# A change to a kernel

A Trainium2 kernel in Tile. Each change is traced through the code before it is run; then its result is given, and at the end why.

## The inputs

From the reference program:

~~~python
D_MODEL = 1024
BATCH = 1
SEQ = 1024
DEPTH = 1
N_META = 16
GRID_W = 64
M_HEADS = 4
M_DV = 256
M_DK = 128
M_INNER = M_HEADS * M_DV
M_CONV = 3
M_CHUNK = 64
NA_HEADS = 8
NA_DH = 64
NA_INNER = NA_HEADS * NA_DH
NA_WIN_H_MAX = 8
NA_WIN_W = 16
NA_SEG_W = NA_WIN_W
NA_REGION_W = 2 * NA_WIN_W
N_BRANCH = 2
D_FF = 4 * D_MODEL
EPS = 1e-6
NEG_LOG_GATE = -1e9
OFF_MX = 0
OFF_MO = OFF_MX + M_INNER
OFF_MG = OFF_MO + M_INNER
OFF_Q = OFF_MG + 4 * M_HEADS
OFF_K = OFF_Q + NA_INNER
OFF_V = OFF_K + NA_INNER
OFF_G = OFF_V + NA_INNER
D_IN_PROJ = OFF_G + N_BRANCH * D_MODEL
kernel_name = "hybrid_mlstm_natten_block"
_first_inputs = setup_inputs
_narrow_inputs = setup_inputs
~~~

The reference program's inputs, by name, type and shape:

~~~text
x: float32 [1, 1024, 1024]
meta_tokens: float32 [16, 1024]
norm1_g: float32 [1024]
w_in: float32 [1024, 5648]
mlstm_conv_w: float32 [3, 1, 1024]
mlstm_conv_b: float32 [1024]
mlstm_wq: float32 [4, 256, 128]
mlstm_wk: float32 [4, 256, 128]
mlstm_gate_b: float32 [4, 4]
mlstm_norm_g: float32 [4, 256]
mlstm_skip: float32 [1024]
na_q_norm_g: float32 [64]
na_k_norm_g: float32 [64]
na_rpb: float32 [8, 15, 31]
na_meta_bias: float32 [8, 16]
w_branch_a: float32 [1024, 1024]
w_branch_b: float32 [512, 1024]
w_out: float32 [1024, 1024]
norm2_g: float32 [1024]
w_ff1: float32 [1024, 4096]
w_ff2: float32 [4096, 1024]
~~~

## The kernel

This version passes the check below. Parts that the changes do not touch are left out, as marked.

~~~python
from collections import deque
from contextlib import ExitStack
import numpy as np
import concourse.bass as bass
import concourse.tile as tile
from concourse import mybir
F32 = mybir.dt.float32
F32R = mybir.dt.float32r
AF = mybir.ActivationFunctionType
OP = mybir.AluOpType
PSUM = bass.MemoryType.PSUM
DRAM = bass.MemoryType.DRAM
D = 1024
S = 1024
NM = 16
L = S + NM
KC = 8
EPS = 1e-6
BIG = 1e30
NB3 = ((0, 256), (256, 384), (640, 400))
NB2 = ((NM, 512), (NM + 512, 512))
REG0 = (0, 8, 24, 32)
NSLOT = 44
FILL = (
# ... lines 25 to 34 left out
GS, GL = 6, 8
KB, FF = 2, 9
D2 = 2
NP_ = 2
AH1, AH2, NE1, NE2, ZH, BULK = 5, 2, 1, 5, 11, 3.0
TCARGS = dict(schedule_with_timeline_sim=True)
C_G1, C_G2, C_CW, C_CB, C_NG, C_SK, C_GQ, C_GK, C_GB, NCOL = 0, 8, 16, 40, 48, 56, 64, 65, 66, 67
K_ID, K_ON, K_CM, NCON = 0, 128, 256, 288
class Filler:
    def __init__(self):
        self.jobs = deque()
        self.done = set()
        self.debt = 0.0
        self.left = 0.0
        self.weight = 0.0
    def add(self, name, gen, cost):
        self.jobs.append((name, gen))
        self.left += cost
    def plan(self, weight):
        self.weight = weight
    def _step(self):
        name, gen = self.jobs[0]
        try:
            c = next(gen)
        except StopIteration:
            self.jobs.popleft()
            self.done.add(name)
            return 0.0
        self.left -= c
        return c
    def fill(self, us):
        self.debt += us
        while self.debt > 0 and self.jobs:
            self.debt -= self._step()
        if not self.jobs:
            self.debt = 0.0
    def share(self, w):
        us = self.left * min(1.0, w / max(self.weight, 1e-9))
        self.weight -= w
        self.fill(us)
    def need(self, name):
        while name not in self.done:
            self._step()
        self.debt = min(self.debt, 0.0)
class Load:
    def __init__(self):
        self.t = {"V": 0.0, "S": 0.0, "G": 0.0, "P": 0.0}
    def add(self, kind, ns):
        if kind == "P":
            self.t["P"] += ns
        else:
            self.t[kind] = max(self.t[kind], self.t["P"]) + ns
    def pick(self, options):
        return min(options, key=lambda o: max(self.t[o[0]], self.t["P"]) + o[1])
class Eng:
    FAST = ("tensor_copy", "tensor_scalar", "memset")
    def __init__(self, eng, kind, load):
        self._e, self._k, self._l = eng, kind, load
    def __getattr__(self, name):
        fn = getattr(self._e, name)
# ... lines 95 to 112 left out
class Weights:
    def __init__(self, nc, slot, raw, ahead, hi, lo):
        self.nc, self.slot, self.raw, self.ahead = nc, slot, raw, ahead
        self.hi, self.lo = hi, lo
        self.srcs = []
        self.raws = {}
        self.parts = {}
        self.n_dma = 0
        self.n_split = 0
    def add(self, src, n):
        self.srcs.append((src, n))
        return len(self.srcs) - 1
    def load_to(self, i):
        while self.n_dma <= min(i, len(self.srcs) - 1):
            src, n = self.srcs[self.n_dma]
            t = self.raw(f"wr{self.n_dma}")
            dst = t[:, 0:n * src.shape[-1]]
            if n > 1:
                dst = dst.rearrange("p (a b) -> p a b", a=n)
            self.nc.sync.dma_start(dst, src)
            self.raws[self.n_dma] = (t, n * src.shape[-1])
            self.n_dma += 1
    def split_to(self, i):
        while self.n_split <= min(i, len(self.srcs) - 1):
            j = self.n_split
            self.load_to(j + self.ahead)
            t, w = self.raws.pop(j)
            h = self.slot(f"wh{j}", F32R)
            l = self.slot(f"wl{j}", F32R)
            self.hi(h[:, 0:w], t[:, 0:w])
            self.lo(l[:, 0:w], t[:, 0:w], h[:, 0:w], 0.5)
            self.parts[j] = (h, l)
            self.n_split += 1
    def get(self, i, ahead=1):
        self.split_to(i + ahead)
        return self.parts.pop(i)
def build(tc, A, taps=None):
    nc = tc.nc
    taps = taps or {}
    load = Load()
    V, SC, GP, PE = (Eng(e, k, load) for e, k in ((nc.vector, "V"), (nc.scalar, "S"), (nc.gpsimd, "G"), (nc.tensor, "P")))
    dma = nc.sync.dma_start
    ctx = ExitStack()
    def tap(name, ap):
        if name in taps:
            dma(taps[name], ap)
    cp = ctx.enter_context(tc.tile_pool(name="const", bufs=1))
    sp = ctx.enter_context(tc.tile_pool(name="slots", bufs=NSLOT))
    psg = ctx.enter_context(tc.tile_pool(name="psg", bufs=2, space=PSUM))
    psx = ctx.enter_context(tc.tile_pool(name="psx", bufs=6, space=PSUM))
    dp = ctx.enter_context(tc.tile_pool(name="scratch", bufs=1, space=DRAM))
    qp = ctx.enter_context(tc.tile_pool(name="tiny", bufs=8))
    def slot(name, dt=F32):
        return sp.tile([128, L], dt, name=name, tag="S")
    def bank(name="x"):
        return psx.tile([128, 512], F32, name=name, tag="x")
    def gbank(name="g"):
        return psg.tile([128, 512], F32, name=name, tag="g")
    def tiny(n=1, name="tn"):
        return qp.tile([128, 8], F32, name=name, tag="tiny")[:, 0:n]
    def free(ap):
        n = 1
        for d in ap.shape[1:]:
            n *= d
        return n
    def copy(out, src, psum=False):
        n = free(out)
        k = load.pick([("V", 65 + n * (1.1 if psum else 0.55)), ("S", 90 + n * 0.85)])[0]
        if k == "V":
            V.tensor_copy(out, src)
        else:
            SC.copy(out, src)
    def either(n, bulk):
        return V if load.pick([("V", 65 + n * 1.15), ("G", (100 + n * 2.3) * bulk)])[0] == "V" else GP
    def rest(out, src, part, bulk=1.0):
        either(free(out), bulk).tensor_sub(out, src, part.bitcast(F32))
    def mm3(out, ah, al, bh, bl, first, last):
        PE.matmul(out, ah, bh, start=first, stop=False)
        PE.matmul(out, ah, bl, start=False, stop=False)
        PE.matmul(out, al, bh, start=False, stop=last)
    cols = cp.tile([128, NCOL], F32, name="cols")
    con = cp.tile([128, NCON], F32, name="con")
# ... lines 195 to 198 left out
    def load_x(t):
        if t == 0:
            dma(xt[0][NM:128, 0:D], A["x"][0:128 - NM, :])
            dma(xt[0][0:NM, 0:D], A["meta"])
        else:
            dma(xt[t][0:rows[t], 0:D], A["x"][t * 128 - NM:t * 128 - NM + rows[t], :])
# ... lines 205 to 211 left out
    ones_r = cp.tile([128, 128], F32R, name="ones_r")
    SC.copy(ones_r, con[:, K_ON:K_ON + 128])
    eps_t = cp.tile([128, 1], F32, name="eps")
    V.memset(eps_t, EPS)
    warm = cp.tile([128, 1], F32, name="warm")
    SC.activation(warm, eps_t, AF.Sqrt)
    def col(i):
        return cols[:, i:i + 1]
    F = Filler()
    W = Weights(nc, slot, slot, 1, copy, rest)
    def wcol(src, c0, kc, width=128):
        return W.add(src[:, c0:c0 + width].rearrange("(k p) c -> p k c", p=128), kc)
    def rstd(out, ss, n, p=128):
        m = ss.shape[-1]
        v = tiny(m, "rv")[0:p]
        a = tiny(m, "ra")[0:p]
        r = tiny(m, "rr")[0:p]
        V.tensor_scalar(v, ss, 1.0 / n, EPS, OP.mult, OP.add)
        SC.activation(a, v, AF.Sqrt)
        V.reciprocal(r, a)
        V.tensor_tensor(a, r, r, OP.mult)
        V.tensor_tensor(a, a, v, OP.mult)
        V.tensor_scalar(a, a, -0.5, 1.5, OP.mult, OP.add)
        V.tensor_tensor(out, r, a, OP.mult)
    w_in = A["w_in"]
    OFF_MO, OFF_MG, OFF_Q, OFF_K, OFF_V, OFF_G = 1024, 2048, 2064, 2576, 3088, 3600
# ... lines 238 to 260 left out
    ss = cp.tile([128, 16], F32, name="ss1")
    rs = cp.tile([128, 16], F32, name="rs1")
    junk = slot("junk")
    def norm1(t):
        p = rows[t]
        x_, s_, r_ = xt[t][0:p, 0:D], ss[0:p, t:t + 1], rs[0:p, t:t + 1]
        SC.activation(junk[0:p, 0:D], x_, AF.Square, accum_out=s_)
        rstd(r_, s_, D, p)
        V.tensor_scalar(x_, x_, r_, None, OP.mult)
    def transpose_group(ts):
        o = slice(ts[0] * 128, ts[-1] * 128 + rows[ts[-1]])
        n = o.stop - o.start
        for k in range(KC):
            pt = bank("pt")
            for t in ts:
                c = t * 128 - o.start
                PE.transpose(pt[:, c:c + rows[t]], xt[t][0:rows[t], k * 128:(k + 1) * 128], ident[0:rows[t], 0:rows[t]])
            g = col(C_G1 + k)
            SC.activation(xh[k][:, o], pt[:, 0:n], AF.Identity, scale=g)
            V.scalar_tensor_tensor(xl[k][:, o], pt[:, 0:n], g, xh[k][:, o].bitcast(F32), OP.mult, OP.subtract)
# ... lines 281 to 292 left out
    for src, dst in ((0, 0), (4, 64), (8, 32), (12, 96)):
        src, dst = slice(src, src + 4), slice(dst, dst + 4)
# ... lines 295 to 297 left out
    def gemm_block(wh, wl, n0, n, ks=KC, act=(xh, xl), off=0):
        ps = gbank()[:, 0:n]
        m = slice(n0 - off, n0 - off + n)
        for k in range(ks):
            c = slice(k * 128, (k + 1) * 128)
            mm3(ps, wh[:, c], wl[:, c], act[0][k][:, m], act[1][k][:, m], k == 0, k == ks - 1)
            yield 3 * n * 0.000422
        return ps
    def gemm_in(wi, blocks, evac, ks=KC, act=(xh, xl), off=0, ahead=1):
        wh, wl = W.get(wi, ahead)
        for b, (n0, n) in enumerate(blocks):
            ps = yield from gemm_block(wh, wl, n0, n, ks, act, off)
            evac(b, n0, n, ps)
    def run(gen):
        while True:
            try:
                next(gen)
            except StopIteration as e:
                return e.value
    xm = {}
    def job_xm(j):
        xm[j] = slot(f"xm{j}")
        yield from gemm_in(w_mx[j], NB3, lambda b, n0, n, ps: copy(xm[j][:, n0:n0 + n], ps, True))
    tmo = {}
    def job_mo(j):
        tmo[j] = slot(f"tmo{j}")
        yield from gemm_in(w_mo[j], NB2, lambda b, n0, n, ps: SC.activation(
            tmo[j][:, n0 - NM:n0 - NM + n], ps, AF.Tanh, scale=0.5))
    msp = ExitStack()
    mp = msp.enter_context(tc.tile_pool(name="m", bufs=2))
    masks = mp.tile([128, 256], F32, name="masks", bufs=1)
    R = 36
# ... lines 330 to 337 left out
        ts = ((2, 3, 4), (5, 6, 7, 8), ())[b]
# ... lines 339 to 349 left out
    tm = mp.tile([128, 8, 4, 2, 4], F32, name="tm", bufs=1)
    kam = mp.tile([NM, 4], F32, name="kam", bufs=1)
    decb = mp.tile([128, 8, 8], F32, name="decb", bufs=1)
    rowd = dp.tile([8, S], F32, name="rowd")
    decd = dp.tile([8, 8], F32, name="decd")
    yad = dp.tile([8, 128, S], F32, name="yad")
    def gate_math():
# ... lines 357 to 359 left out
        ch = lambda t, p=slice(0, R): t[p, NM:L].rearrange("p (c t) -> p c t", t=128)
# ... lines 361 to 379 left out
        sc = mp.tile([R, 4, 8], F32, name="gsc", bufs=1)
# ... lines 381 to 396 left out
        dm = mp.tile([R, 1], F32, name="dm", bufs=1)
# ... lines 398 to 417 left out
    LI, WI, KA, GI = 0, 1, 2, 3
    def conv(u, e):
        j = 2 * u + e
        x_, c_ = xm[j], slot(f"xc{j}")
        SC.activation(c_, x_, AF.Identity, scale=col(C_CW + 8 + j), bias=col(C_CB + j))
        V.scalar_tensor_tensor(c_[:, 1:L], x_[:, 0:L - 1], col(C_CW + j), c_[:, 1:L], OP.mult, OP.add)
        V.scalar_tensor_tensor(c_[:, 0:L - 1], x_[:, 1:L], col(C_CW + 16 + j), c_[:, 0:L - 1], OP.mult, OP.add)
        t_ = slot(f"xt{j}")
        SC.activation(t_, c_, AF.Tanh, scale=0.5)
        V.scalar_tensor_tensor(c_, t_, 1.0, c_, OP.add, OP.mult)
        sx[j] = c_
    def conv_split(u, e):
        j = 2 * u + e
        h_, l_ = slot(f"xch{j}", F32R), slot(f"xcl{j}", F32R)
        copy(h_, sx[j])
        rest(l_, sx[j], h_)
        xcs[u, e] = h_, l_
    va = lambda t: t.rearrange("p (c e) -> p c e", c=4)
    xcs = {}
    def head_a(u, after_conv=lambda: None):
        wr = mp.tile([128, 4, 128], F32, name="wqkr", tag="wqkr", bufs=1)
# ... lines 439 to 447 left out
        wqk = mp.tile([128, 1024], F32R, name="wqk", tag="wqk", bufs=1)
# ... lines 449 to 453 left out
        vm = mp.tile([NM, 2, 260], F32R, name="vmm", tag="vmm", bufs=1)
# ... lines 455 to 495 left out
    def head_b(u, xc, wv, vh, vl, vm, qk_):
        qh, ql, kf = qk_
        kh, kl = slot(f"kh{u}", F32R), slot(f"kl{u}", F32R)
# ... lines 499 to 506 left out
        kt = mp.tile([128, 1024], F32, name="kt", tag="kt", bufs=1)
# ... lines 508 to 515 left out
        kmh = mp.tile([NM, 128], F32R, name="kmh", tag="kmh", bufs=1)
        kml = mp.tile([NM, 128], F32R, name="kml", tag="kml", bufs=1)
# ... lines 518 to 545 left out
        def kw(d, c):
            h_ = mp.tile([128, 128], F32R, name="kwh", tag=f"kwh{d}")
            l_ = mp.tile([128, 128], F32R, name="kwl", tag=f"kwl{d}")
            s = tm[:, c, KA, d, u:u + 1]
            src = kt[:, c * 128:(c + 1) * 128]
            SC.activation(h_, src, AF.Copy, scale=s)
            V.scalar_tensor_tensor(l_, src, s, h_.bitcast(F32), OP.mult, OP.subtract)
            return h_, l_
        def state(d, cprev, ps, c):
            c_ = mp.tile([128, 260], F32, name="C", tag=f"C{d}")
            if cprev is None:
                V.tensor_copy(c_[:, 0:258], ps[:, 0:258])
            else:
                V.scalar_tensor_tensor(c_[:, 0:258], cprev[:, 0:258], decb[:, d * 4 + u, c:c + 1], ps[:, 0:258],
                                       OP.mult, OP.add)
            h_ = mp.tile([128, 260], F32R, name="Ch", tag=f"Ch{d}")
            l_ = mp.tile([128, 260], F32R, name="Cl", tag=f"Cl{d}")
            copy(h_[:, 0:258], c_[:, 0:258])
            rest(l_[:, 0:258], c_[:, 0:258], h_[:, 0:258], 1.0)
            return c_, h_, l_
# ... lines 566 to 569 left out
        C = [state(0, None, pu, 0), None]
        kws = [kw(0, 0), kw(1, 7)]
        seen = [False] * 8
        ssh = mp.tile([128, 8], F32, name="ssh", tag="ssh")
        rsh = mp.tile([128, 8], F32, name="rsh", tag="rsh")
        def finish(cs):
            for c in cs:
                jk = mp.tile([128, 256], F32, name="jk", tag="jk", bufs=1)
                SC.activation(jk, hv[c // 4][:, c % 4], AF.Square, accum_out=ssh[:, c:c + 1])
            for c in (cs[0], cs[2]):
                rstd(rsh[:, c:c + 2], ssh[:, c:c + 2], 256)
            for c in cs:
                V.tensor_scalar(hv[c // 4][:, c % 4], hv[c // 4][:, c % 4], rsh[:, c:c + 1], None, OP.mult)
        def finish2(cs):
            for e in range(2):
                j = 2 * u + e
                pt = bank("pt")
                for i, c in enumerate(cs):
                    PE.transpose(pt[:, i * 128:(i + 1) * 128], hv[c // 4][:, c % 4, e * 128:(e + 1) * 128], ident)
                for i in (0, 2):
                    n0 = cs[i] * 128
                    o = ya[j][:, n0:n0 + 256]
                    V.scalar_tensor_tensor(o, pt[:, i * 128:i * 128 + 256], col(C_NG + j), o, OP.mult, OP.add)
                    V.scalar_tensor_tensor(o, tmo[j][:, n0:n0 + 256], 1.0, o, OP.add, OP.mult)
        for i in range(8):
# ... lines 595 to 619 left out
            for d in range(2):
                n_ = mp.tile([128, 258], F32, name="nn", tag=f"nn{d}")
# ... lines 622 to 664 left out
        def end():
            finish2((0, 1, 6, 7))
            for j in (2 * u, 2 * u + 1):
                dma(yad[j], ya[j])
                tap(f"ya{j}", ya.pop(j))
        return end
    rpbd = dp.tile([4, 16, 8, 480], F32, name="rpbd")
    mbias = cp.tile([128, 8, NM], F32, name="mbias")
# ... lines 673 to 685 left out
    NAT = {}
    def job_na(u):
        qf = slot(f"nqf{u}")
        yield from gemm_in(w_q[u], NB2, lambda b, n0, n, ps: copy(qf[:, n0 - NM:n0 - NM + n], ps, True),
                           ahead=1)
        kf = slot(f"nkf{u}")
        yield from gemm_in(w_k[u], NB3, lambda b, n0, n, ps: copy(kf[:, n0:n0 + n], ps, True),
                           ahead=1)
        NAT[u] = (qf, kf)
    def split_v(ps, out):
        src = ps.rearrange("p (b h c) -> p b h c", h=2, c=64)
        out = out.rearrange("p (b e c) -> p b e c", e=4, c=64)
        hi = out[:, :, 0:4:3, :]
        copy(hi, src, True)
        V.tensor_sub(out[:, :, 1:3, :], src, hi.bitcast(F32))
# ... lines 701 to 719 left out
        SC.activation(sk, sk, AF.Ln, scale=1.0 / 64, bias=eps_t)
        GP.tensor_copy(sq[:, S:L], sk[:, 0:NM])
        SC.activation(sq, sq, AF.Exp, scale=-0.5)
        SC.activation(sk, sk, AF.Exp, scale=-0.5)
        for _ in range(6):
# ... lines 725 to 728 left out
        for h_ in range(2):
# ... lines 730 to 748 left out
    LOC, MET = (NM, 0), (0, 384)
    tiles = [(u, s_, h_) for u in range(4) for s_ in range(4) for h_ in range(2)]
    vreg, smat, pts, vmeta, kreg = {}, {}, {}, {}, {}
    def s0(i):
        u, s_, h_ = tiles[i]
        qs, k2, kl, vf = NAT[u]
        if h_ == 0:
            kreg[u, s_] = NP.tile([128, 2, 544], F32R, name="kreg", tag="kreg", bufs=KB)
# ... lines 757 to 783 left out
    def s1(i):
        P = PT_[i % NP_]
# ... lines 786 to 800 left out
    def s2(i):
        u, s_, h_ = tiles[i]
        vf = NAT[u][-1]
        if i % 8 == 0:
            vt = NP.tile([128, 128], F32, name="vt")
# ... lines 806 to 810 left out
            vm = NP.tile([128, 256], F32R, name="vm", tag="vm", bufs=2)
# ... lines 812 to 814 left out
        if h_ == 0:
# ... lines 816 to 820 left out
            v_ = NP.tile([128, 1024], F32R, name="vreg", tag="vreg", bufs=2)
            split_v(pv, v_)
            vreg[u, s_] = v_
        P = PT_[i % NP_]
# ... lines 825 to 836 left out
    def two(t, c, d):
        return t[:, 0:1024].rearrange("p (b q) -> p b q", q=128)[:, c:c + d + 1:d, :]
    def s3(i):
        u, s_, h_ = tiles[i]
# ... lines 841 to 858 left out
        lo_ = NP.tile([128, 256], F32, name="plo", tag="plo", bufs=2)
# ... lines 860 to 866 left out
    GE = 16 * 0.65
    GX = 24 * 1040 * 0.000422
    gated = dp.tile([8, 128, S], F32, name="gated")
    ga = {}
    def job_gb(j):
        g_ = slot(f"gb{j}")
        yield from gemm_in(w_gb[j], NB2, lambda b, n0, n, ps: SC.activation(
            g_[:, n0 - NM:n0 - NM + n], ps, AF.Tanh, scale=0.5))
        dma(gated[j], g_[:, 0:S])
    def job_ga(j):
        def ev(b, n0, n, ps):
            if j % 2 == 0:
                ga[j // 2, b] = slot(f"ga{j}{b}")
            SC.activation(ga[j // 2, b][:, (j % 2) * 512:(j % 2) * 512 + 512], ps, AF.Tanh, scale=0.5)
        yield from gemm_in(w_ga[j], NB2, ev)
# ... lines 882 to 914 left out
    NP = nsp.enter_context(tc.tile_pool(name="nap", bufs=1))
    KR = NP.tile([128, 2, 544], F32R, name="kr")
    GP.memset(KR[64:128, 0].bitcast(F32), 0.0)
    GP.memset(KR[0:64, 1].bitcast(F32), 0.0)
    BT = [NP.tile([128, 2, 400], F32, name=f"bt{i}") for i in range(2)]
    PT_ = [NP.tile([128, 2, 528], F32, name=f"P{i}") for i in range(NP_)]
# ... lines 921 to 925 left out
    for i in range(n + D2 + 1):
# ... lines 927 to 935 left out
        if i < n:
            s1(i)
        F.share(1)
        if 0 <= i - D2 - 1 < n:
# ... lines 940 to 948 left out
    LP = ctx.enter_context(tc.tile_pool(name="late", bufs=1))
    W.raw = lambda name: LP.tile([128, 1024], F32, name=name, tag="wr", bufs=3)
    W.ahead = 2
    def late(name, dt=F32):
        return LP.tile([128, 1024], dt, name=name, tag="r", bufs=7)
    share_gp = [1.0]
    def lo(e):
        return slice(e * 512, e * 512 + 512)
    def sub(out, a, b):
        either(free(out), share_gp[0]).tensor_sub(out, a, b)
    def add(out, a, b):
        either(free(out), share_gp[0]).tensor_add(out, a, b)
    def hilo(src, name):
        h_, l_ = slot(name + "h", F32R), slot(name + "l", F32R)
        SC.copy(h_[:, 0:S], src[:, 0:S])
        rest(l_[:, 0:S], src[:, 0:S], h_[:, 0:S], share_gp[0])
        return h_, l_
    gbd = dp.tile([4, 2, 128, 1024], F32, name="gbd")
    ybs = []
    for j in range(8):
        if f"ga{j}" not in F.done:
            F.add(f"ga{j}", job_ga(j), GE)
    for u in range(4):
        F.fill(12)
        ybs.append(hilo(yb[u], f"yb{u}"))
    while F.jobs:
        F.fill(12)
    gb = {}
    def load_gb(p):
        for h_ in range(2):
            gb[p, h_] = slot(f"gbq{p}{h_}")
            dma(gb[p, h_][:, 0:1024].rearrange("p (e t) -> p e t", e=2),
                gated[2 * p:2 * p + 2, :, h_ * 512:h_ * 512 + 512].rearrange("e p t -> p e t"))
    def ev_b(j):
        def ev(b, n0, n, ps):
            o = gb[j // 2, b][:, lo(j % 2)]
            V.scalar_tensor_tensor(o, o, 1.0, ps, OP.add, OP.mult)
            if j % 2 == 1:
                dma(gbd[j // 2, b], gb.pop((j // 2, b))[:, 0:1024])
        return ev
    ASIDE = {1: "A11", 2: "A12", 3: "S4", 4: "A22", 5: "S1", 6: "S2", 7: "S3"}
    def s_parts(q, z, name):
        s1 = [slot(f"{name}s1{i}") for i in range(2)]
        for i in range(2):
            add(s1[i][:, 0:S], q[1, i][:, 0:S], q[1, 2 + i][:, 0:S])
            z["S1", i] = hilo(s1[i], f"{name}s1{i}")
        yield
        for i in range(2):
            a11, a21 = q[0, i], q[1, i]
            sub(a21[:, 0:S], a11[:, 0:S], a21[:, 0:S])
            sub(a11[:, 0:S], s1[i][:, 0:S], a11[:, 0:S])
            z["S2", i] = hilo(a11, f"{name}s2{i}")
        yield
        for i in range(2):
            z["S3", i] = hilo(q[1, i], f"{name}s3{i}")
        yield
        for i in range(2):
            z["A22", i] = hilo(q[1, 2 + i], f"{name}a22{i}")
        yield
        for i in range(2):
            sub(q[0, 2 + i][:, 0:S], q[0, 2 + i][:, 0:S], q[0, i][:, 0:S])
            z["S4", i] = hilo(q[0, 2 + i], f"{name}s4{i}")
        yield
    LATE_C = (("w10", 1), ("w10", 2), ("w11", 1))
    class Cols:
        def __init__(self, name, src, z, out, raw_slot):
            self.name, self.src, self.z, self.out, self.raw_slot = name, src, z, out, raw_slot
            self.r, self.c, self.t = {}, {}, {}
            self.gen = self.parts()
        def raw(self, e):
            if e not in self.r:
                n = f"{self.name}r{e}"
                t = slot(n) if self.raw_slot else LP.tile([128, 1024], F32, name=n, tag="wr", bufs=3)
                dma(t[:, 0:1024].rearrange("p (k c) -> p k c", k=8),
                    self.src[:, e * 128:e * 128 + 128].rearrange("(k p) c -> p k c", p=128))
                self.r[e] = t
            return self.r[e]
        def part(self, i, src):
            c = late("c", F32R) if (self.name, i) in LATE_C else slot(f"{self.name}c{i}", F32R)
            SC.copy(c[:, 0:512], src)
            rest(c[:, 512:1024], src, c[:, 0:512], share_gp[0])
            self.c[i] = c
        def parts(self):
            e = self.raw(0)
            b11, b21 = e[:, 0:512], e[:, 512:1024]
            self.part(1, b11)
            yield
            self.part(2, b21)
            yield
            o = self.raw(1)
            b12, b22 = o[:, 0:512], o[:, 512:1024]
            tt = late("tt")
            t1, t2 = tt[:, 0:512], tt[:, 512:1024]
            sub(t1, b12, b11)
            sub(t2, b22, t1)
            self.part(6, t2)
            yield
            sub(b12, b22, b12)
            self.part(7, b12)
            yield
            self.part(5, t1)
            yield
            sub(b21, b21, t2)
            self.part(4, b21)
            yield
            self.part(3, b22)
            self.r = None
            yield
        def prep(self, i, q):
            while i not in self.c:
                next(self.gen)
        def spare(self):
            if "sp" not in self.t:
                self.t["sp"] = late("sp")
            return self.t["sp"]
        def mul(self, i, q):
            ps = gbank("pf") if i in (1,2) else bank("pf")
            c = self.c.pop(i)
            for k in range(4):
                h_, l_ = self.z[ASIDE[i], k // 2]
                m = lo(k % 2)
                mm3(ps, c[:, k * 128:(k + 1) * 128], c[:, 512 + k * 128:512 + (k + 1) * 128], h_[:, m], l_[:, m],
                    k == 0, k == 3)
            t = self.t
            if i == 1:
                pu = late("pu")
                t["p1"], t["u2"] = pu[:, 0:512], pu[:, 512:1024]
                SC.copy(t["p1"], ps)
# ... lines 1077 to 1088 left out
            else:
                self.out(0, 1, ps, t["u2"])
    class Rows:
        def __init__(self, name, quarters, out):
            self.name, self.quarters, self.out = name, quarters, out
            self.q, self.z, self.w = {}, {}, {}
            self.gen = {}
        def load(self, q):
            if q not in self.q:
                self.q[q] = self.quarters(q)
        def part(self, q, i, a, b):
            self.z[q, i] = hilo(a, f"{self.name}z{q}{i}")
            self.w[q, i] = hilo(b, f"{self.name}w{q}{i}")
        def parts(self, q):
            self.load(q)
            c = slice(0, 1024)
            (a11, a12, a21, a22), (b11, b12, b21, b22) = [[t[:, c] for t in x] for x in self.q[q]]
            self.q[q] = None
            self.part(q, 1, a11, b11)
            yield
            self.part(q, 2, a12, b21)
            yield
            s1, t1 = late("s1")[:, c], late("t1")[:, c]
            add(s1, a21, a22)
            sub(t1, b12, b11)
            sub(a21, a11, a21)
            sub(a11, s1, a11)
            sub(a12, a12, a11)
            sub(b11, b22, t1)
            sub(b12, b22, b12)
            sub(b21, b21, b11)
            for i, a, b in ((6, a11, b11), (7, a21, b12), (5, s1, t1), (4, a22, b21), (3, a12, b22)):
                self.part(q, i, a, b)
                yield
        def prep(self, i, q):
            if q not in self.gen:
                self.gen[q] = self.parts(q)
            while (q, i) not in self.z:
                next(self.gen[q])
        def mul(self, i, q):
            if q == 0:
                self.ps = [bank("pf") for _ in range(4)]
            z, w = self.z.pop((q, i)), self.w.pop((q, i))
            for t in range(4):
                for a in range(2):
                    m = slice(a * 512 + t * 128, a * 512 + t * 128 + 128)
                    mm3(self.ps[t], z[0][:, m], z[1][:, m], w[0][:, lo(a)], w[1][:, lo(a)],
                        q == 0 and a == 0, q == 1 and a == 1)
            if q == 1:
                for t in range(4):
                    self.out(i, t, self.ps[t])
    seq, before, after, ready = [], {}, {}, {}
    done = 0
    def ensure(n, now):
        nonlocal done
        while done <= min(n, len(seq) - 1) and ready.get(done, 0) <= now:
            o, i, q = seq[done]
            o.prep(i, q)
            done += 1
    za = {}
    yq = {}
    def load_ya(h_):
        for i in range(4):
            yq[h_, i] = slot(f"yq{h_}{i}")
            dma(yq[h_, i][:, 0:1024].rearrange("p (e t) -> p e t", e=2),
                yad[2 * i:2 * i + 2, :, h_ * 512:h_ * 512 + 512].rearrange("e p t -> p e t"))
    def out_a(p):
        def out(h_, e, ps, addend):
            g, b = ga[p, h_][:, lo(e)], gb[p, h_][:, lo(e)]
            c = cols_a[p].spare()[:, 512:1024]
            V.tensor_add(c, ps, addend)
            V.scalar_tensor_tensor(g, g, 1.0, c, OP.add, OP.mult)
            V.scalar_tensor_tensor(g, b, 2.0, g, OP.mult, OP.add)
        return out
    cols_a = [Cols(f"wa{p}", A["w_a"][:, p * 256:p * 256 + 256], za, out_a(p), False) for p in range(4)]
    sy = s_parts(yq, za, "y")
    NBS = ((0, 512), (512, 512))
    load_gb(0)
    for j in range(8):
        if j == 7:
            cols_a[0].prep(2, 0)
        if j % 2 == 0 and j < 6:
            load_gb(j // 2 + 1)
# ... lines 1172 to 1174 left out
        if j in (3, 4):
            for i in (0, 1):
                za["A11" if j == 3 else "A12", i] = hilo(yq[0, 2 * (j - 3) + i], f"ya{j}{i}")
        if j >= 5:
            next(sy)
    ybs = None
    for _ in sy:
        pass
    zs = {}
    zf = {}
    zz = {}
    hx = []
    oa = {}
    h2d = dp.tile([S, D], F32, name="h2d")
    def norm2(t):
        zs[t] = late("jk2") if t % 4 < 2 else slot("jk2")
        SC.activation(zs[t][:, 0:D], hx[t][:, 0:D], AF.Square, accum_out=ss[:, t:t + 1])
        rstd(rs[:, t:t + 1], ss[:, t:t + 1], D)
        V.tensor_scalar(zs[t][:, 0:D], hx[t][:, 0:D], rs[:, t:t + 1], None, OP.mult)
    def zt(h_, ks):
        for k in ks:
            pt = bank("pt")
            for i in range(4):
                PE.transpose(pt[:, i * 128:(i + 1) * 128], zs[h_ * 4 + i][:, k * 128:(k + 1) * 128], ident)
            if k % 2 == 0:
                zf[h_, k // 2] = slot(f"zf{h_}{k}")
            o = zf[h_, k // 2][:, lo(k % 2)]
            if load.pick([("V", 65 + 512 * 1.1), ("S", 90 + 512 * 0.85)])[0] == "V":
                V.tensor_scalar(o, pt, col(C_G2 + k), None, OP.mult)
            else:
                SC.activation(o, pt, AF.Copy, scale=col(C_G2 + k))
    def out_quarters(q):
        a = [ga[p, h_] for p, h_ in ((q, 0), (2 + q, 0), (q, 1), (2 + q, 1))]
        b = []
        for kh in range(2):
            for ch in range(2):
                t = slot(f"wo{q}{kh}{ch}")
                r0 = kh * 512 + q * 256
                dma(t[:, 0:1024].rearrange("p (a c) -> p a c", a=2),
                    A["w_out"][r0:r0 + 256, ch * 512:ch * 512 + 512].rearrange("(a p) c -> p a c", p=128))
                b.append(t)
        return a, b
    def load_x2(t):
        x_ = slot(f"hx{t}")
        dma(x_[:, 0:D], A["x"][t * 128:(t + 1) * 128, :])
        hx.append(x_)
    def out_o(i, t, ps):
        if t == 0 and i in (1, 6):
            oa[i] = [slot(f"oa{i}{n}") for n in range(2)]
        x = lambda j: oa[j][t // 2][:, lo(t % 2)]
        h11, h12 = hx[t][:, 0:512], hx[t][:, 512:1024]
        if i in (5, 7, 4):
            h21, h22 = hx[4 + t][:, 0:512], hx[4 + t][:, 512:1024]
        def acc(o, a):
            V.scalar_tensor_tensor(o, ps, 0.25, a, OP.mult, OP.add)
        if i == 1:
            SC.activation(x(1), ps, AF.Copy, scale=0.25)
            acc(h11, h11)
        elif i == 2:
            acc(h11, h11)
        elif i == 6:
            acc(x(6), x(1))
            add(h12, h12, x(6))
        elif i == 5:
            acc(h12, h12)
            acc(h22, h22)
        elif i == 3:
            acc(h12, h12)
            finish_h(t)
        elif i == 7:
            acc(x(6), x(6))
            add(h21, h21, x(6))
            add(h22, h22, x(6))
        else:
            acc(h21, h21)
            finish_h(4 + t)
    def finish_h(t):
        dma(h2d[t * 128:(t + 1) * 128, :], hx[t][:, 0:D])
        norm2(t)
    out_p = Rows("po", out_quarters, out_o)
    z2d = dp.tile([16, 2, 128, 1024], F32, name="z2d")
    def out_1(p):
        zq, cnt = {}, [0, 0]
        def out(h_, e, ps, addend):
            if h_ not in zq:
                zq[h_] = slot(f"zq{p}{h_}")
            o = zq[h_][:, lo(e)]
            V.tensor_add(o, ps, addend)
            V.scalar_tensor_tensor(o, o, 0.0, o, OP.max, OP.mult)
            cnt[h_] += 1
            if cnt[h_] == 2:
                dma(z2d[p, h_], zq.pop(h_)[:, 0:1024])
        return out
    cols_1 = [Cols(f"w1{p}", A["w_ff1"][:, p * 256:p * 256 + 256], zz, out_1(p), p < 3) for p in range(16)]
    acc, HQ = {}, {2: (0, 0), 3: (0, 1), 4: (1, 0), 5: (1, 1)}
    NG = 4
    def quarters2(g):
        def get(q):
            a, b = [], []
            c = 2 * g + q
            for h_ in range(2):
                for kh in range(2):
                    t = slot(f"zr{c}{kh}{h_}")
                    dma(t[:, 0:1024], z2d[2 * c + kh, h_])
                    a.append(t)
            for kh in range(2):
                for ch in range(2):
                    t = slot(f"w2r{c}{kh}{ch}")
                    r0 = (4 * c + 2 * kh) * 128
                    dma(t[:, 0:1024].rearrange("p (a c) -> p a c", a=2),
                        A["w_ff2"][r0:r0 + 256, ch * 512:ch * 512 + 512].rearrange("(a p) c -> p a c", p=128))
                    b.append(t)
            return a, b
        return get
    def load_h2(name, i):
        h_, ch = HQ[i]
        ts = []
        for n in range(2):
            t = slot(f"{name}{n}")
            r0 = h_ * 512 + n * 256
            dma(t[:, 0:1024].rearrange("p (a c) -> p a c", a=2),
                h2d[r0:r0 + 256, ch * 512:ch * 512 + 512].rearrange("(a p) c -> p a c", p=128))
            ts.append(t)
        return ts
    def out_2(g):
        def out(i, t, ps):
            if g == 0 and t == 0:
                acc[i] = load_h2(f"acc{i}", i) if i in (2, 3, 4) else [slot(f"acc{i}{n}") for n in range(2)]
            if g == NG - 1 and i == 1 and t == 0:
                acc["h"] = load_h2("hq", 5)
            x = lambda j: acc[j][t // 2][:, lo(t % 2)]
            if g == 0 and i not in (2, 3, 4):
                SC.copy(x(i), ps)
            else:
                V.tensor_add(x(i), x(i), ps)
            if g < NG - 1:
                return
            if i == 2:
                add(x(2), x(2), x(1))
            elif i == 6:
                add(x(6), x(6), x(1))
            elif i == 7:
                add(x(7), x(7), x(6))
                add(x(4), x(4), x(7))
            elif i == 5:
                add(x(3), x(3), x(6))
                add(x(3), x(3), x(5))
                add(x(5), x(5), x(7))
                add(x(5), x(5), x("h"))
            if i in HQ:
                h_, ch = HQ[i]
                r0 = h_ * 512 + t * 128
                dma(A["out"][r0:r0 + 128, ch * 512:ch * 512 + 512], x(i))
        return out
    rows_2 = [Rows(f"f{g}", quarters2(g), out_2(g)) for g in range(NG)]
    def group(objs, early):
        for o in objs[:early]:
            seq.extend([(o, 1, 0), (o, 2, 0)])
        for o in objs[:early]:
            seq.extend([(o, i, 0) for i in (6, 7, 5)+(3,4)])
        for o in objs[early:]:
            seq.extend([(o, i, 0) for i in (1, 6, 2, 7, 5)+(3,4)])
    def hook(d, n, fn):
        d.setdefault(n, []).append(fn)
    group(cols_a, NE1)
    n_o = len(seq)
    seq += [(out_p, i, q) for i in (1, 2, 6, 5, 3, 7, 4) for q in range(2)]
    n_1 = len(seq)
    group(cols_1, NE2)
    n_2 = len(seq)
    seq += [(o, i, q) for o in rows_2 for i in (1, 2, 6, 7, 5, 4, 3) for q in range(2)]
    for p in range(4):
        n = next(k for k, x in enumerate(seq) if x[0] is cols_a[p])
        hook(before, max(n - 3, 0), lambda p=p: load_gba(p))
        hook(before, n, lambda p=p: (cols_a[p].raw(0), cols_a[p].raw(1)))
    def load_gba(p):
        for h_ in range(2):
            gb[p, h_] = slot(f"gba{p}{h_}")
            dma(gb[p, h_][:, 0:1024], gbd[p, h_])
    for k in range(n_o, n_o + 14):
        ready[k] = n_o - 0 if k < n_o + 3 else n_o
    for t in range(4):
        hook(before, n_o - 7 + t, lambda t=t: load_x2(t))
        hook(before, n_o + 2 + t, lambda t=t: load_x2(t + 4))
    ready[n_1] = n_o + 11
    def z_half(k0):
        zt(0, range(k0, k0 + 4))
        for i in range(2):
            zz["A11" if k0 == 0 else "A12", i] = hilo(zf[0, k0 // 2 + i], f"za{k0}{i}")
    hook(before, n_o + ZH, lambda: z_half(0))
    hook(before, n_o + ZH + 1, lambda: z_half(4))
    for p in range(NE2):
        hook(before, n_o + 9 + p, lambda p=p: cols_1[p].raw(0))
    hook(before, n_1 - 0, lambda: ensure(n_1 + 2 * NE2 - 1, n_1))
    hook(before, n_1, lambda: zt(1, range(8)))
    sz = s_parts(zf, zz, "z")
    for k in range(NE2):
        hook(before, n_1 + 2 * k + 3, lambda: next(sz))
    for p in range(16):
        n = next(k for k, x in enumerate(seq) if x[0] is cols_1[p] and x[1] == (6 if p < NE2 else 1))
        hook(before, n - 7 if p >= NE2 else max(n - 5, n_1 + 2 * NE2), lambda p=p: (cols_1[p].raw(0), cols_1[p].raw(1)))
    for g in range(1, NG):
        for q in range(2):
            hook(before, n_2 + 14 * g - 5 + 3 * q, lambda g=g, q=q: rows_2[g].load(q))
    for n, (o, i, q) in enumerate(seq):
        for fn in before.get(n, ()):
            fn()
        share_gp[0] = BULK if n >= n_1 + 2 * NE2 + 14 else 1.5 if n<n_o else 1.5 if n<n_1 else 1.0
        ah = AH2 if n >= n_2 or n_o <= n < n_1 - 6 else AH1
        if n_1 <= n < n_1 + 2 * NE2:
            ah = n_1 + 2 * NE2 - 1 - n
        ensure(n + ah, n)
        o.mul(i, q)
    ctx.close()
def layout(inp):
    f = lambda n: np.ascontiguousarray(np.asarray(inp[n]))
    out = {}
    out["x"] = f("x").reshape(S, D)
    out["meta"] = f("meta_tokens")
    out["w_in"] = f("w_in")
    out["w_a"] = f("w_branch_a")
    out["w_b"] = f("w_branch_b")
    out["w_out"] = f("w_out")
    out["w_ff1"] = f("w_ff1")
    out["w_ff2"] = f("w_ff2")
    out["wq"] = f("mlstm_wq")
    out["wk"] = f("mlstm_wk")
    out["mbias"] = f("na_meta_bias")
    cols = np.zeros((128, NCOL), np.float32)
    pk = lambda a: a.reshape(-1, 128).T
    cols[:, C_G1:C_G1 + 8] = pk(f("norm1_g"))
    cols[:, C_G2:C_G2 + 8] = pk(f("norm2_g"))
    cols[:, C_CW:C_CW + 24] = pk(f("mlstm_conv_w").reshape(3 * 1024))
    cols[:, C_CB:C_CB + 8] = pk(f("mlstm_conv_b"))
    cols[:, C_NG:C_NG + 8] = pk(f("mlstm_norm_g").reshape(1024))
    cols[:, C_SK:C_SK + 8] = pk(f("mlstm_skip"))
    cols[:, C_GQ] = np.tile(f("na_q_norm_g"), 2)
    cols[:, C_GK] = np.tile(f("na_k_norm_g"), 2)
    gb = f("mlstm_gate_b")
    for i, p in enumerate((0, 64, 32, 96)):
        cols[p:p + 4, C_GB] = gb[i]
    out["cols"] = cols
    con = np.zeros((128, NCON), np.float32)
    con[:, K_ID:K_ID + 128] = np.eye(128, dtype=np.float32)
    con[0:64, K_ON:K_ON + 64] = 1.0
    con[64:128, K_ON + 64:K_ON + 128] = 1.0
# ... lines 1421 to 1433 left out
def kernel(**inputs):
    import concourse.bacc as bacc
    from concourse.bass_utils import run_bass_kernel_spmd
    arrays = layout(inputs)
    nc = bacc.Bacc("TRN2", target_bir_lowering=False, num_devices=1, dynamic_dma_scratch_size=1024)
    aps = {n: nc.dram_tensor(n, a.shape, mybir.dt.from_np(a.dtype), kind="ExternalInput").ap()
           for n, a in arrays.items()}
    aps["out"] = nc.dram_tensor("out", (S, D), F32, kind="ExternalOutput").ap()
    with tile.TileContext(nc, **TCARGS) as tc:
        build(tc, aps)
    r = run_bass_kernel_spmd(nc, [arrays], core_ids=[0])
    return np.asarray(r.results[0]["out"]).reshape(1, S, D)
~~~

## The check

Each version is built for the chip and then run in the instruction-level simulator with its race detector on. The run must end, and the outputs must be finite and agree with the reference within bounds. A version can fail by a data race, a semaphore race, a deadlock, NaN or inf, wrong values, a read of memory that it has not written, or a refusal by the build. The simulator fills memory that was never written with NaN and refuses most reads of bytes that still belong to an earlier tile. Tile gives a tile its slot at its first write; tiles of one tag take their slots in the order in which the code first writes them, while other ready work may be reordered; a deadlock over slots is found when the kernel is built. The race detector takes semaphore waits and drains, with what follows from them, as order. Queue order serves between TensorE's matmuls and transposes, except in the row-tile case below; on another engine it does not order a compute instruction's write after an earlier compute instruction's read, whatever the distance. It also counts as data races, when nothing orders them, two engines on one PSUM bank and 32-partition quadrant, reads included; two matmuls from different row tiles of one tiling mode into one bank and quadrant; and two Pool instructions in which different Q7 cores both read or both write the same 16 partitions, the cores being counted from each operand's start partition. A wait on an engine's compute instruction covers its earlier compute instructions. Most reads of SBUF or PSUM bytes last written under another tensor's name are refused, padding included.

## Change 1, to the kernel above

~~~diff
--- before.py
+++ after.py
@@ -36,7 +36,7 @@
 KB, FF = 2, 9
 D2 = 2
 NP_ = 2
-AH1, AH2, NE1, NE2, ZH, BULK = 5, 2, 1, 5, 11, 3.0
+AH1, AH2, AH3, NE1, NE2, NT2, ZH, BULK = 5, 2, 3, 1, 5, 2, 11, 3.0
 TCARGS = dict(schedule_with_timeline_sim=True)
 C_G1, C_G2, C_CW, C_CB, C_NG, C_SK, C_GQ, C_GK, C_GB, NCOL = 0, 8, 16, 40, 48, 56, 64, 65, 66, 67
 K_ID, K_ON, K_CM, NCON = 0, 128, 256, 288
@@ -951,6 +951,8 @@
     W.ahead = 2
     def late(name, dt=F32):
         return LP.tile([128, 1024], dt, name=name, tag="r", bufs=7)
+    def raw_late(name):
+        return LP.tile([128, 1024], F32, name=name, tag="wr", bufs=3)
     share_gp = [1.0]
     def lo(e):
         return slice(e * 512, e * 512 + 512)
@@ -1019,8 +1021,7 @@
             if e not in self.r:
                 n = f"{self.name}r{e}"
                 t = slot(n) if self.raw_slot else LP.tile([128, 1024], F32, name=n, tag="wr", bufs=3)
-                dma(t[:, 0:1024].rearrange("p (k c) -> p k c", k=8),
-                    self.src[:, e * 128:e * 128 + 128].rearrange("(k p) c -> p k c", p=128))
+                dma(t[:, 0:1024], self.src[e])
                 self.r[e] = t
             return self.r[e]
         def part(self, i, src):
@@ -1089,26 +1090,35 @@
             else:
                 self.out(0, 1, ps, t["u2"])
     class Rows:
-        def __init__(self, name, quarters, out):
-            self.name, self.quarters, self.out = name, quarters, out
+        def __init__(self, name, quarters, out, tmp):
+            self.name, self.quarters, self.out, self.tmp = name, quarters, out, tmp
             self.q, self.z, self.w = {}, {}, {}
             self.gen = {}
         def load(self, q):
             if q not in self.q:
                 self.q[q] = self.quarters(q)
-        def part(self, q, i, a, b):
-            self.z[q, i] = hilo(a, f"{self.name}z{q}{i}")
-            self.w[q, i] = hilo(b, f"{self.name}w{q}{i}")
+        def part(self, q, i, a, b, da=None, db=None):
+            self.z[q, i] = self.split(a, da, f"{self.name}z{q}{i}")
+            self.w[q, i] = self.split(b, db, f"{self.name}w{q}{i}")
+        def split(self, t, src, name):
+            if src is None:
+                return hilo(t, name)
+            h_, l_ = slot(name + "h", F32R), slot(name + "l", F32R)
+            SC.copy(h_[:, 0:S], t)
+            SC.activation(l_[:, 0:S], h_[:, 0:S].bitcast(F32), AF.Copy, scale=-1.0)
+            nc.gpsimd.dma_start(l_[:, 0:S], src, accum_op=OP.add)
+            return h_, l_
         def parts(self, q):
             self.load(q)
             c = slice(0, 1024)
-            (a11, a12, a21, a22), (b11, b12, b21, b22) = [[t[:, c] for t in x] for x in self.q[q]]
+            (a11, a12, a21, a22), (b11, b12, b21, b22) = [[t[:, c] for t, _ in x] for x in self.q[q]]
+            (_, _, _, d22), (_, _, e21, e22) = [[src for _, src in x] for x in self.q[q]]
             self.q[q] = None
             self.part(q, 1, a11, b11)
             yield
-            self.part(q, 2, a12, b21)
+            self.part(q, 2, a12, b21, None, e21)
             yield
-            s1, t1 = late("s1")[:, c], late("t1")[:, c]
+            s1, t1 = self.tmp("s1")[:, c], self.tmp("t1")[:, c]
             add(s1, a21, a22)
             sub(t1, b12, b11)
             sub(a21, a11, a21)
@@ -1117,8 +1127,10 @@
             sub(b11, b22, t1)
             sub(b12, b22, b12)
             sub(b21, b21, b11)
-            for i, a, b in ((6, a11, b11), (7, a21, b12), (5, s1, t1), (4, a22, b21), (3, a12, b22)):
-                self.part(q, i, a, b)
+            n = None
+            for i, a, b, da, db in ((6, a11, b11, n, n), (7, a21, b12, n, n), (5, s1, t1, n, n), (4, a22, b21, d22, n),
+                                    (3, a12, b22, n, e22)):
+                self.part(q, i, a, b, da, db)
                 yield
         def prep(self, i, q):
             if q not in self.gen:
@@ -1160,7 +1172,7 @@
             V.scalar_tensor_tensor(g, g, 1.0, c, OP.add, OP.mult)
             V.scalar_tensor_tensor(g, b, 2.0, g, OP.mult, OP.add)
         return out
-    cols_a = [Cols(f"wa{p}", A["w_a"][:, p * 256:p * 256 + 256], za, out_a(p), False) for p in range(4)]
+    cols_a = [Cols(f"wa{p}", A["w_a"][2 * p:2 * p + 2], za, out_a(p), False) for p in range(4)]
     sy = s_parts(yq, za, "y")
     NBS = ((0, 512), (512, 512))
     load_gb(0)
@@ -1204,15 +1216,13 @@
             else:
                 SC.activation(o, pt, AF.Copy, scale=col(C_G2 + k))
     def out_quarters(q):
-        a = [ga[p, h_] for p, h_ in ((q, 0), (2 + q, 0), (q, 1), (2 + q, 1))]
+        a = [(ga[p, h_], None) for p, h_ in ((q, 0), (2 + q, 0), (q, 1), (2 + q, 1))]
         b = []
         for kh in range(2):
             for ch in range(2):
                 t = slot(f"wo{q}{kh}{ch}")
-                r0 = kh * 512 + q * 256
-                dma(t[:, 0:1024].rearrange("p (a c) -> p a c", a=2),
-                    A["w_out"][r0:r0 + 256, ch * 512:ch * 512 + 512].rearrange("(a p) c -> p a c", p=128))
-                b.append(t)
+                dma(t[:, 0:1024], A["w_out"][kh * 2 + q, ch])
+                b.append((t, None))
         return a, b
     def load_x2(t):
         x_ = slot(f"hx{t}")
@@ -1251,7 +1261,7 @@
     def finish_h(t):
         dma(h2d[t * 128:(t + 1) * 128, :], hx[t][:, 0:D])
         norm2(t)
-    out_p = Rows("po", out_quarters, out_o)
+    out_p = Rows("po", out_quarters, out_o, late)
     z2d = dp.tile([16, 2, 128, 1024], F32, name="z2d")
     def out_1(p):
         zq, cnt = {}, [0, 0]
@@ -1265,7 +1275,7 @@
             if cnt[h_] == 2:
                 dma(z2d[p, h_], zq.pop(h_)[:, 0:1024])
         return out
-    cols_1 = [Cols(f"w1{p}", A["w_ff1"][:, p * 256:p * 256 + 256], zz, out_1(p), p < 3) for p in range(16)]
+    cols_1 = [Cols(f"w1{p}", A["w_ff1"][2 * p:2 * p + 2], zz, out_1(p), p < 3) for p in range(16)]
     acc, HQ = {}, {2: (0, 0), 3: (0, 1), 4: (1, 0), 5: (1, 1)}
     NG = 4
     def quarters2(g):
@@ -1275,33 +1285,33 @@
             for h_ in range(2):
                 for kh in range(2):
                     t = slot(f"zr{c}{kh}{h_}")
-                    dma(t[:, 0:1024], z2d[2 * c + kh, h_])
-                    a.append(t)
+                    src = z2d[2 * c + kh, h_]
+                    dma(t[:, 0:1024], src)
+                    a.append((t, src))
             for kh in range(2):
                 for ch in range(2):
                     t = slot(f"w2r{c}{kh}{ch}")
-                    r0 = (4 * c + 2 * kh) * 128
-                    dma(t[:, 0:1024].rearrange("p (a c) -> p a c", a=2),
-                        A["w_ff2"][r0:r0 + 256, ch * 512:ch * 512 + 512].rearrange("(a p) c -> p a c", p=128))
-                    b.append(t)
+                    src = A["w_ff2"][2 * c + kh, ch]
+                    dma(t[:, 0:1024], src)
+                    b.append((t, src))
             return a, b
         return get
-    def load_h2(name, i):
+    def load_h2(ts, i):
         h_, ch = HQ[i]
-        ts = []
-        for n in range(2):
-            t = slot(f"{name}{n}")
+        for n, t in enumerate(ts):
             r0 = h_ * 512 + n * 256
             dma(t[:, 0:1024].rearrange("p (a c) -> p a c", a=2),
                 h2d[r0:r0 + 256, ch * 512:ch * 512 + 512].rearrange("(a p) c -> p a c", p=128))
-            ts.append(t)
         return ts
     def out_2(g):
         def out(i, t, ps):
             if g == 0 and t == 0:
-                acc[i] = load_h2(f"acc{i}", i) if i in (2, 3, 4) else [slot(f"acc{i}{n}") for n in range(2)]
+                new = {2: (slot, slot), 3: (slot, slot), 4: (raw_late, raw_late), 5: (late, raw_late)}.get(i, (late, late))
+                acc[i] = [fn(f"acc{i}{n}") for n, fn in enumerate(new)]
+                if i in (2, 3, 4):
+                    load_h2(acc[i], i)
             if g == NG - 1 and i == 1 and t == 0:
-                acc["h"] = load_h2("hq", 5)
+                acc["h"] = load_h2([slot(f"hq{n}") for n in range(2)], 5)
             x = lambda j: acc[j][t // 2][:, lo(t % 2)]
             if g == 0 and i not in (2, 3, 4):
                 SC.copy(x(i), ps)
@@ -1326,7 +1336,7 @@
                 r0 = h_ * 512 + t * 128
                 dma(A["out"][r0:r0 + 128, ch * 512:ch * 512 + 512], x(i))
         return out
-    rows_2 = [Rows(f"f{g}", quarters2(g), out_2(g)) for g in range(NG)]
+    rows_2 = [Rows(f"f{g}", quarters2(g), out_2(g), slot) for g in range(NG)]
     def group(objs, early):
         for o in objs[:early]:
             seq.extend([(o, 1, 0), (o, 2, 0)])
@@ -1340,7 +1350,8 @@
     n_o = len(seq)
     seq += [(out_p, i, q) for i in (1, 2, 6, 5, 3, 7, 4) for q in range(2)]
     n_1 = len(seq)
-    group(cols_1, NE2)
+    group(cols_1[:-NT2], NE2)
+    seq += [(o, i, 0) for i in (1, 6, 2, 7, 5, 3, 4) for o in cols_1[-NT2:]]
     n_2 = len(seq)
     seq += [(o, i, q) for o in rows_2 for i in (1, 2, 6, 7, 5, 4, 3) for q in range(2)]
     for p in range(4):
@@ -1375,12 +1386,14 @@
         hook(before, n - 7 if p >= NE2 else max(n - 5, n_1 + 2 * NE2), lambda p=p: (cols_1[p].raw(0), cols_1[p].raw(1)))
     for g in range(1, NG):
         for q in range(2):
-            hook(before, n_2 + 14 * g - 5 + 3 * q, lambda g=g, q=q: rows_2[g].load(q))
+            hook(before, n_2 + 14 * g - 7 + 3 * q, lambda g=g, q=q: rows_2[g].load(q))
+    for q in range(2):
+        hook(before, n_2 - 10 + 5 * q, lambda q=q: rows_2[0].load(q))
     for n, (o, i, q) in enumerate(seq):
         for fn in before.get(n, ()):
             fn()
-        share_gp[0] = BULK if n >= n_1 + 2 * NE2 + 14 else 1.5 if n<n_o else 1.5 if n<n_1 else 1.0
-        ah = AH2 if n >= n_2 or n_o <= n < n_1 - 6 else AH1
+        share_gp[0] = 1e6 if n >= n_2 - 8 else BULK if n >= n_1 + 2 * NE2 + 14 else 1.5 if n < n_1 else 1.0
+        ah = AH3 if n >= n_2 else AH2 if n_o <= n < n_1 - 6 else AH1
         if n_1 <= n < n_1 + 2 * NE2:
             ah = n_1 + 2 * NE2 - 1 - n
         ensure(n + ah, n)
@@ -1392,11 +1405,15 @@
     out["x"] = f("x").reshape(S, D)
     out["meta"] = f("meta_tokens")
     out["w_in"] = f("w_in")
-    out["w_a"] = f("w_branch_a")
+    blk = lambda w, n: np.ascontiguousarray(
+        w.reshape(w.shape[0] // 128, 128, -1, n).transpose(2, 1, 0, 3)).reshape(-1, 128, w.shape[0] // 128 * n)
+    qtr = lambda w: np.ascontiguousarray(
+        w.reshape(-1, 2, 128, 2, 512).transpose(0, 3, 2, 1, 4)).reshape(-1, 2, 128, 1024)
+    out["w_a"] = blk(f("w_branch_a"), 128)
     out["w_b"] = f("w_branch_b")
-    out["w_out"] = f("w_out")
-    out["w_ff1"] = f("w_ff1")
-    out["w_ff2"] = f("w_ff2")
+    out["w_out"] = qtr(f("w_out"))
+    out["w_ff1"] = blk(f("w_ff1"), 128)
+    out["w_ff2"] = qtr(f("w_ff2"))
     out["wq"] = f("mlstm_wq")
     out["wk"] = f("mlstm_wk")
     out["mbias"] = f("na_meta_bias")
~~~

### Trace

1. The diff in order.
   - Constants: `AH3=3` and `NT2=2` are added.
   - `raw_late`: a new allocator on tag `"wr"` of pool `late`, bufs=3, [128,1024] F32.
   - `Cols.raw`: loads `self.src[e]` into the same tile, contiguously.
   - `Rows`: gains `tmp` and `split`. `split` makes h on ScalarE, then -h, then a GpSimd accumulating DMA into l (tag `"S"`).
   - `parts`: uses sources `d22`, `e21`, `e22`; s1/t1 come from `tmp`.
   - `out_quarters`, `quarters2`: return (tile, source) pairs and use blocked weights.
   - `load_h2`, `out_2`: the accumulators move to tags `"r"` (7 bufs), `"wr"` (3) and `"S"` (44).
   - `seq`: the last two `cols_1` objects are interleaved item by item.
   - Hooks, `share_gp` and lookahead are retimed.
   - `layout`: `blk` and `qtr` repack four weights.

2. Repacking, `blk`. For w [1024,N], the reshape gives (k, p, e, c), and `transpose(2,1,0,3)` gives (e, p, k, c), flattened to [N/128,128,1024]. The old load put column block e into "p k c". `A["w_a"][2*p:2*p+2]` starts at column block 2p, which equals column 256p. The values match.

3. Repacking, `qtr`. The reshape gives (row/256, a, p, ch, col), and the transpose gives (row/256, ch, p, a, col). `w_out` had r0 = kh*512+q*256, so r0/256 = 2kh+q, the index used. `w_ff2` had r0 = (4c+2kh)*128, so r0/256 = 2c+kh, also the index used. Closed.

4. Does each accumulate source still hold the tile's value? List a is (h0k0, h0k1, h1k0, h1k1), so `d22` is the source of a22, and a22 is only read by `add(s1, a21, a22)`. List b is (b11,b12,b21,b22). `e21` is used in part 2, before `sub(b21,b21,b11)`. b22 is only read by two subs, so `e22` is valid. The result is -h + src, the low part. For `out_p` every source is None and `hilo` runs.

5. Is the accumulating DMA legal and ordered? The Trainium skill's DMA page ties accumulation and casting to SWDGE, and this DMA is issued from `nc.gpsimd`. Its destination is SBUF and its source DRAM, so PSUM is not involved. An accumulate reads its destination, so it needs the ScalarE write first. Both name `l_`, and Tile tracks that dependency. `z2d` is written earlier through its own tile name. The skill does not say whether an F32R accumulating destination has a further restriction, so a small doubt remains.

6. Accumulators on tag `"r"`: i=1 takes 2, 6 takes 2, 7 takes 2, and 5 takes 1, which makes 7 of 7. `Rows` of `rows_2` now uses `slot` for s1/t1, so no further `late` tile follows. Tag `"wr"`: i=5 takes 1 and i=4 takes 2, 3 of 3, after all `Cols` raws. These fit, provided that the earlier raws drain.

7. Do the raws drain? In `cols_1`, `raw_slot` is `p < 3`, so objects 14 and 15 use tag `"wr"` with 3 bufs. Let n be the first index of object 14. Its hook at n-7 issues 14r0 and 14r1. Object 15 starts at n+1, so its hook at n-6 issues 15r0 and 15r1. The write order on the tag is 13r0, 13r1, 14r0, 14r1, 15r0, 15r1.

8. Lifetimes of the raws. In `parts`, r0 holds b11 and b21, and its last access is `sub(b21, b21, t2)` with `self.part(4, b21)`. r1 holds b12 and b22, and its last access is `self.part(3, b22)`. Part 4 also still reads r0 after parts 6, 7 and 5. With all of 13's raws released, 14r0, 14r1 and 15r0 fill the three slots. 15r1 then needs one of those three to be released.

9. Prep order for the interleaved tail `for i in (1, 6, 2, 7, 5, 3, 4) for o in cols_1[-NT2:]`:
   - (14,1): c14_1. (15,1): c15_1.
   - (14,6): c14_2, tt14, c14_6.
   - (15,6): c15_2, tt15, `sub(t1, b12, b11)` reading 15r1, then c15_6.
   - (14,2), (15,2): nothing new.
   - (14,7): c14_7. (15,7): c15_7. Then c14_5, c15_5.
   - (14,3): c14_4, then c14_3. (15,3): c15_4, c15_3.

10. Could 14's part 4 run early and release 14r0? Its first output c14_4 is `slot(f"{self.name}c{i}", F32R)` on tag `"S"`, since `LATE_C` names only w10 and w11. Tiles of one tag are first written in code order, so c14_4 comes after c15_6. c15_6 is computed from t2, which needs 15r1. 15r1 waits for 14r0, 14r1 or 15r0:
    - 14r0 waits for part 4 of 14, whose c14_4 stands behind c15_6.
    - 14r1 waits for c14_3, later still.
    - 15r0 waits for part 4 of 15, which needs t2 of 15 and therefore 15r1.
    
    Every path returns to 15r1. More slots on tag `"S"` do not help, because the chain rests on first-write order.

11. Does the passing code hold a similar overlap, which would contradict this count? In the early group, objects 3 and 4 also use `"wr"`: 3r0, 4r0 and 3r1 fill three slots and 4r1 waits. There `for i in (6, 7, 5)+(3,4)` runs object by object, so 3's parts 4 and 3 are prepared before 4's part 6 reads 4r1. Object 3 drains first and no cycle forms. For objects 5 to 13 each object likewise finishes its parts before the next reads its second raw. Three buffers suited that order; item-by-item interleaving needs four.

12. Tag `"r"` during the tail: pu13, sp13, tt14 and tt15, then pu14, pu15 and the spares as 13's end. Visible tiles stay within 7. Some of `mul` is left out and is not judged; it does not shorten the lifetime of a raw in `parts`.

13. Remaining places. The `rows_2` loads at n_2-10 and n_2-5 take slots on `"S"`; their z2d sources for c=0 and c=1 come from p=0..3, finished long before. The g=1 loads come later and read c=2 and c=3. No value fault is seen.

14. Forecast: the tail of `cols_1` needs four `"wr"` tiles live with three slots, and the cycle holds on every schedule that keeps first-write order. That is a deadlock over slots, found at build. Second, and only possible, is a builder refusal of the accumulating DMA into F32R.

Verdict before the run: it deadlocks (chance of passing: 8 in 100).

### Result

The version deadlocked.

~~~text
DeadlockException: Deadlock detected!
Tile w115r1_12846 (needed by I-12847, InstDMACopy from kernel.py::1024) is waiting for a slot of tag 'wr' of pool 'late' (bufs=3); all of that tag's slots are held by w114r0_12818, w114r1_12820, w115r0_12844.
Tile pf_13054 (needed by I-13055, InstMatmult from kernel.py::111) is waiting for a slot of tag 'g' of pool 'psg' (bufs=2); all of that tag's slots are held by pf_12966, pf_12985.
If the tiles on a line above must be live at the same time, raise bufs= for their tag or give some of them another tag.
  line 1459, in kernel: with tile.TileContext(nc, **TCARGS) as tc:
~~~

## Trying a fix

Step 10 names it: w115r1 is 15r1, and the holders w114r0, w114r1 and w115r0 fill the three "wr" slots. The psg line likely follows, as pu14 stands behind tt15 on tag "r". Both of object 15's raws need slots outside "wr".

~~~diff
--- before.py
+++ after.py
@@ -1276,5 +1276,5 @@
                 dma(z2d[p, h_], zq.pop(h_)[:, 0:1024])
         return out
-    cols_1 = [Cols(f"w1{p}", A["w_ff1"][2 * p:2 * p + 2], zz, out_1(p), p < 3) for p in range(16)]
+    cols_1 = [Cols(f"w1{p}", A["w_ff1"][2 * p:2 * p + 2], zz, out_1(p), p < 3 or p == 15) for p in range(16)]
     acc, HQ = {}, {2: (0, 0), 3: (0, 1), 4: (1, 0), 5: (1, 1)}
     NG = 4
~~~

Object 15's raws move to tag "S", so objects 14 and 15 need only two "wr" slots and `tt` of 15 can be written. On "S", a count of `zz`, the column parts, the `zq` tiles and the early `rows_2` loads stays near 41 of 44 with the two raws. No space is added. The remaining risks are a miscount on "S" and a refusal or value fault from the accumulating DMA into F32R, which the deadlock hid. Chance of passing: 70 in 100.

The patched version passed the check.

The patched version passed, so the accumulating DMA into F32R is no fault for the check; it was not run on a chip. The patch cures the deadlock and keeps the interleaved tail; it gives up two slots of tag "S". "Both of object 15's raws need slots outside "wr"" is false: with 15r1 alone moved, the three others fill three slots, a form not run. The run did not measure "near 41 of 44".

## Why change 1 failed

The rule is Tile's: tiles of one tag are first written in code order, so on tag `"S"` `c14_4`, with which the release of 14r0 begins, cannot be written before `c15_6`, and `c15_6` needs 15r1, the tile that waits on tag `"wr"`. Before the change, object 14's parts 4 and 3 were prepared before object 15's part 6, so its raws could drain. The patch leaves two tail raws on `"wr"` and removes the cycle for the check. `AH3` acts only for `n >= n_2` and plays no part.

On a chip. The build stops while the instructions are being ordered, so no program exists and nothing reaches a chip.

The trace in hindsight. Steps 7 to 10 decided it and hold. Step 4 is false in "a22 is only read by `add(s1, a21, a22)`" and, of b22, "only read by two subs". `SC.copy(h_[:, 0:S], t)` in `split` also reads both, in parts 4 and 3; neither is overwritten first, so its conclusion stands. The patched version keeps the accumulating DMA into F32R, which settles the doubt of step 5 for the build and simulator. The Trainium skill's DMA page says that a float32r destination always casts, and that casts belong to GpSimd. Step 12's "stay within 7" rested partly on left-out lines of `mul`. The stuck `pf` was not foreseen.

To carry over. When objects that used to run one after another are interleaved item by item, recount the tiles of each tag that are live together. Then follow first-write order to see whether the release of a held slot stands behind the tile that waits for it.
